# A change to a kernel

A Trainium2 kernel in Tile. Each change is traced through the code before it is run; then its result is given, and at the end why.

## The inputs

From the reference program:

~~~python
D_MODEL = 1024
BATCH = 1
SEQ = 256
DEPTH = 2
N_META = 16
BLOCK_Q = 128
HEAD_DIM = 128
FOX_HEADS = 4
SB_HEADS = 4
FOX_WIDTH = FOX_HEADS * HEAD_DIM
SB_WIDTH = SB_HEADS * HEAD_DIM
LRU_WIDTH = 512
LRU_BLOCKS = 8
LRU_BLOCK_DIM = LRU_WIDTH // LRU_BLOCKS
LRU_C = 8.0
CONV_WIDTH = 4
N_BRANCH = 3
D_FF = 2816
N_EXPERTS = 8
TOP_K = 2
D_FF_EXPERT = 3584
N_DENSE = (DEPTH + 1) // 2
N_MOE = DEPTH // 2
RMS_EPS = 1e-6
NEG = -1e30
SPLIT_SIZES = (3 * FOX_WIDTH, FOX_HEADS, 3 * SB_WIDTH, LRU_WIDTH, LRU_WIDTH, N_BRANCH * D_MODEL)
IN_COLS = 3 * FOX_WIDTH + FOX_HEADS + 3 * SB_WIDTH + 2 * LRU_WIDTH + N_BRANCH * D_MODEL
kernel_name = 'hybrid_fox_stickbreak_rglru_moe'
_drawn_inputs = setup_inputs
def setup_inputs(seed: int = 0) -> dict:
    key = jax.random.key(seed)
    ks = iter(jax.random.split(key, 40))
    f32 = jnp.float32
    def nrm(shape, scale):
        return jax.random.normal(next(ks), shape, f32) * scale
    u = jax.random.uniform(next(ks), (DEPTH, LRU_WIDTH), f32, 0.9, 0.999)
    a_base = u ** (1.0 / LRU_C)
    lru_lambda = jnp.log(a_base) - jnp.log1p(-a_base)
    return {
        'x': nrm((BATCH, SEQ, D_MODEL), 1.0),
        'meta_tokens': nrm((N_META, D_MODEL), 1.0),
        'g_mix': 1.0 + nrm((DEPTH, D_MODEL), 0.02),
        'w_in': nrm((DEPTH, D_MODEL, IN_COLS), D_MODEL ** -0.5),
        'b_forget': 3.0 + nrm((DEPTH, FOX_HEADS), 0.5),
        'b_gate': nrm((DEPTH, N_BRANCH * D_MODEL), 0.02),
        'conv_w': nrm((DEPTH, CONV_WIDTH, LRU_WIDTH), CONV_WIDTH ** -0.5),
        'conv_b': nrm((DEPTH, LRU_WIDTH), 0.02),
        'lru_wa': nrm((DEPTH, LRU_BLOCKS, LRU_BLOCK_DIM, LRU_BLOCK_DIM), LRU_BLOCK_DIM ** -0.5),
        'lru_ba': nrm((DEPTH, LRU_WIDTH), 0.02),
        'lru_wx': nrm((DEPTH, LRU_BLOCKS, LRU_BLOCK_DIM, LRU_BLOCK_DIM), LRU_BLOCK_DIM ** -0.5),
        'lru_bx': nrm((DEPTH, LRU_WIDTH), 0.02),
        'lru_lambda': lru_lambda,
        'w_fox_o': nrm((DEPTH, FOX_WIDTH, D_MODEL), FOX_WIDTH ** -0.5),
        'w_sb_o': nrm((DEPTH, SB_WIDTH, D_MODEL), SB_WIDTH ** -0.5),
        'w_lru_o': nrm((DEPTH, LRU_WIDTH, D_MODEL), LRU_WIDTH ** -0.5),
        'w_out': nrm((DEPTH, D_MODEL, D_MODEL), D_MODEL ** -0.5),
        'g_ffn': 1.0 + nrm((DEPTH, D_MODEL), 0.02),
        'ffn_w_gate': nrm((N_DENSE, D_MODEL, D_FF), D_MODEL ** -0.5),
        'ffn_w_up': nrm((N_DENSE, D_MODEL, D_FF), D_MODEL ** -0.5),
        'ffn_w_down': nrm((N_DENSE, D_FF, D_MODEL), D_FF ** -0.5),
        'router_w': nrm((N_MOE, D_MODEL, N_EXPERTS), D_MODEL ** -0.5),
        'moe_w_gate': nrm((N_MOE, N_EXPERTS, D_MODEL, D_FF_EXPERT), D_MODEL ** -0.5),
        'moe_w_up': nrm((N_MOE, N_EXPERTS, D_MODEL, D_FF_EXPERT), D_MODEL ** -0.5),
        'moe_w_down': nrm((N_MOE, N_EXPERTS, D_FF_EXPERT, D_MODEL), D_FF_EXPERT ** -0.5),
        'g_final': 1.0 + nrm((D_MODEL,), 0.02),
    }
def setup_inputs(seed=0):
    import zlib
    import numpy as np
    out = dict(_drawn_inputs(seed))
    spreads = {}
    factors = {'b_gate': 2.87, 'lru_ba': 12.923, 'lru_bx': 7.556, 'g_final': 7.935}
    for name, (base, spread) in spreads.items():
        noise = np.random.default_rng([zlib.crc32(name.encode()), seed]).standard_normal(out[name].shape)
        drawn = base * np.exp(spread * noise) if base else spread * noise
        out[name] = __import__('jax').numpy.asarray(drawn.astype(out[name].dtype))
    for name, factor in factors.items():
        out[name] = (out[name] * factor).astype(out[name].dtype)
    return out
~~~

## The kernel

This version passes the check below. Parts that the changes do not touch are left out, as marked.

~~~python
import math
from contextlib import ExitStack
import concourse.bass as bass
import concourse.tile as tile
from concourse import mybir
F32 = mybir.dt.float32
F32R = mybir.dt.float32r
BF16 = mybir.dt.bfloat16
I32 = mybir.dt.int32
AF = mybir.ActivationFunctionType
OP = mybir.AluOpType
AX = mybir.AxisListType
PSUM = bass.MemoryType.PSUM
P = 128
D = 1024
KD = D // P
N_META = 16
SEQ = 256
T = N_META + SEQ
DEPTH = 2
HEADS = 4
LT = 4
CONV = 4
FT = 22
NEXP = 8
FE = 3584
FJ = FE // 512
EPS = 1e-6
NEG = -1e30
QSCALE = 128 ** -0.5
UNIT = 2048
HALF = 1024
DENSE_UNITS = 109
EXP_UNITS = 42
UNITS = DENSE_UNITS + NEXP * EXP_UNITS
def expert_order():
    seq = []
    for e0 in range(0, NEXP, 2):
        steps = [("gu", e, j) for e in (e0, e0 + 1) for j in range(FJ)]
        for i, (_, e, j) in enumerate(steps):
            seq.append(("gu", e, j))
            if i:
                seq.append(("d",) + steps[i - 1][1:])
        seq.append(("d",) + steps[-1][1:])
    return seq
_PCOLS = [
# ... lines 47 to 50 left out
POFF = {}
# ... lines 52 to 55 left out
PCOLS = _o
QT = ((0, 16, 416), (16, 128, 272), (144, 128, 0))
class Stream:
    def __init__(self, nc, w, raws, hl, nhl, first, last):
        self.nc, self.w = nc, w
        self.ring = list(raws)
        self.at = 0
        self.hl, self.nhl = hl, nhl
        self.next_dma, self.end = first, last
        self.next_hi = self.next_lo = 2 * first
        self.cur = 2 * first - 1
        self.units, self.halves = {}, {}
        self.pos = 0
    def more(self, *makers):
        n = len(makers)
        self.ring = self.ring[self.at:] + self.ring[:self.at] + list(makers)
        self.at = len(self.ring) - n
        for _ in range(n):
            self.dma()
    def dma(self, halves=False):
        if self.next_dma >= self.end:
            return
        t = self.ring[self.at]()
        self.at = (self.at + 1) % len(self.ring)
        if halves:
            for i in range(2):
                self.nc.sync.dma_start(t[:, i * HALF:(i + 1) * HALF], self.w[self.next_dma][:, i * HALF:(i + 1) * HALF])
        else:
            self.nc.sync.dma_start(t, self.w[self.next_dma])
        self.units[self.next_dma] = t
        self.next_dma += 1
    def high(self):
        h = self.next_hi
        u, s = divmod(h, 2)
        src = self.units[u][:, s * HALF:(s + 1) * HALF]
        hi = self.hl.tile([P, HALF], F32R, name="whi", bufs=self.nhl + 1)
        self.nc.scalar.activation(hi, src, AF.Copy)
        self.halves[h] = [hi, src]
        self.next_hi += 1
    def low(self):
        h = self.next_lo
        hi, src = self.halves[h]
        lo = self.hl.tile([P, HALF], F32R, name="wlo", bufs=self.nhl)
        self.nc.vector.tensor_tensor(lo, src, hi.bitcast(F32), op=OP.subtract)
        self.halves[h] = (hi, lo)
        self.next_lo += 1
        if h % 2:
            del self.units[h // 2]
            self.dma()
    def ahead(self, n):
        while self.next_hi < min(self.cur + n + 1, 2 * self.end):
            self.high()
        while self.next_lo < min(self.cur + n, 2 * self.end):
            self.low()
    def block(self, width):
        if self.pos % HALF == 0:
            self.halves.pop(self.cur, None)
            self.cur += 1
            self.ahead(self.nhl)
        o = self.pos % HALF
        self.pos += width
        hi, lo = self.halves[self.cur]
        return hi[:, o:o + width], lo[:, o:o + width]
def build(tc, nc, A, out, dbg=None):
    ctx = ExitStack()
    with ctx:
        ctx.enter_context(tc.manual_schedule())
        _build(ctx, tc, nc, A, out, dbg or {})
def _build(ctx, tc, nc, A, out, dbg):
    V, S, G, PE = nc.vector, nc.scalar, nc.gpsimd, nc.tensor
    w = A["w"]
    NRAW, NHL, NRAWB, NRAWC = 5, 4, 4, 0
    def units_of(pool, n):
        return [lambda: pool.tile([P, UNIT], F32, name="raw")] * n
    const = ctx.enter_context(tc.tile_pool(name="const", bufs=1))
    rawp = ctx.enter_context(tc.tile_pool(name="rawp", bufs=NRAW))
    hlp = ctx.enter_context(tc.tile_pool(name="hlp", bufs=NHL))
    psum = ctx.enter_context(tc.tile_pool(name="psum", bufs=1, space=PSUM))
    dense = ExitStack()
    late = ctx.enter_context(tc.tile_pool(name="late", bufs=1, side="right"))
    def late_tile(nm):
        return late.tile([P, KD, T], F32R, name=nm)
    def late_unit(nm):
        return lambda: late_tile(nm).rearrange("p c t -> p (c t)")[:, :UNIT].bitcast(F32)
    dn = dense.enter_context(tc.tile_pool(name="dn", bufs=1, side="right"))
    BANKS = {"acc": 3, "s": 2, "t": 2, "o": 1}
    turn = [0, ("acc", "s", "t", "acc", "s", "t", "acc")]
    def wide():
        turn[0] += 1
        return bank(turn[1][turn[0] % len(turn[1])])
    def bank(tag):
        return psum.tile([P, 512], F32, name=tag, bufs=BANKS[tag])
    par = const.tile([P, PCOLS], F32, name="par")
    S.dma_start(par, A["par"])
    hA = dn.tile([P, KD, T], F32, name="hT")
    hT = [hA[:, c, :] for c in range(KD)]
    hsrc = A["hT"].rearrange("p (c t) -> p c t", c=KD)
    nc.sync.dma_start(hA[:, 0:2, :], hsrc[:, 0:2, :])
    st = Stream(nc, w, units_of(rawp, NRAW), hlp, NHL, 0, dbg.get("units", UNITS))
    st.dma(True)
    for c in range(2, KD, 2):
        nc.sync.dma_start(hA[:, c:c + 2, :], hsrc[:, c:c + 2, :])
    for _ in range(NRAW - 1):
        st.dma()
    def pp(name, layer, n, j=0):
        o, c = POFF[name]
        per = c // DEPTH
        return par[:, o + layer * per + j:o + layer * per + j + n]
    ones = const.tile([P, P], F32, name="ones")
    G.memset(ones, 1.0)
    onesr = const.tile([P, P], F32R, name="onesr")
    G.tensor_copy(onesr, ones)
    eps = const.tile([P, 1], F32, name="eps")
    G.memset(eps, EPS)
    warm = const.tile([P, 1], F32, name="warm")
    S.activation(warm, eps, AF.Square)
    ident = const.tile([P, P], F32, name="ident")
    G.memset(ident, 0.0)
    G.affine_select(ident, ident, pattern=[[-1, P]], compare_op=OP.not_equal, fill=1.0, base=0,
                    channel_multiplier=1)
    def mm3(ps, wh, wl, xh, xl, start, stop):
        PE.matmul(ps, lhsT=wh, rhs=xh, start=start, stop=False)
        PE.matmul(ps, lhsT=wh, rhs=xl, start=False, stop=False)
        PE.matmul(ps, lhsT=wl, rhs=xh, start=False, stop=stop)
    def split_to(hi, lo, src):
        S.activation(hi, src, AF.Copy)
        V.tensor_tensor(lo, src, hi.bitcast(F32), op=OP.subtract)
    def log1p_a(x, a, b):
        V.tensor_scalar(a, x, 2.0, None, op0=OP.add)
        V.reciprocal(a, a)
        V.tensor_tensor(a, x, a, op=OP.mult)
        V.tensor_tensor(b, a, a, op=OP.mult)
    def log1p_b(a, b, c, ks=(15, 13, 11, 9, 7, 5, 3, 1)):
        for k in ks:
            if k == 15:
                V.tensor_scalar(c, b, 1.0 / 17, None, op0=OP.mult)
            V.scalar_tensor_tensor(c, c, 1.0 / k, b if k > 1 else a, op0=OP.add, op1=OP.mult)
            if k == 1:
                V.tensor_scalar(c, c, 2.0, None, op0=OP.mult)
    lo_, lc = POFF["lam"]
    c8 = const.tile([P, 2, lc], F32, name="c8")
    def softplus_steps():
        lam = par[:, lo_:lo_ + lc]
        tm = [const.tile([P, lc], F32, name=f"sp{i}") for i in range(4)]
# ... lines 200 to 211 left out
    class Norm:
        def __init__(self, g, layer):
            self.g, self.layer = g, layer
            self.ps = bank("o")
            self.sq = {}
            self.h, self.l = [], []
            self.xs = [late_tile("xh"), late_tile("xl")]
        def split(self, c):
            g = pp(self.g, self.layer, 1, c)
            a, b = (x[:, c, :] for x in self.xs)
            S.activation(a, hT[c], AF.Copy, scale=g)
            V.scalar_tensor_tensor(b, hT[c], g, a.bitcast(F32), op0=OP.mult, op1=OP.subtract)
            self.h.append(a)
            self.l.append(b)
        def square(self, c, last=False):
            sq = dn.tile([P, T], F32, name="sq", bufs=2)
            S.activation(sq, hT[c], AF.Square)
            self.sq[c] = [sq]
            if not last:
                sh = dn.tile([P, T], F32R, name="sqh", bufs=2)
                sl = dn.tile([P, T], F32R, name="sql", bufs=2)
                split_to(sh, sl, sq)
                self.sq[c] = [sh, sl]
        def sums(self, c):
            q = self.sq.pop(c)
            for i, x in enumerate(q):
                PE.matmul(self.ps[:, :T], lhsT=ones if len(q) == 1 else onesr, rhs=x, start=c == 0 and i == 0,
                          stop=c == KD - 1 and i == len(q) - 1)
        def rstd(self):
            r = dn.tile([P, T], F32, name="rstd", bufs=2)
            S.activation(r, self.ps[:, :T], AF.Sqrt, bias=eps, scale=1.0 / D)
            V.reciprocal(r, r)
            return r
    def gemm(x, n, a, kn, t0=0):
        for k in range(kn):
            wh, wl = st.block(P)
            mm3(a[:, :n], wh, wl, x.h[k][:, t0:t0 + n], x.l[k][:, t0:t0 + n], k == 0, k == kn - 1)
        return a
    class Pair:
        def __init__(self, h, l):
            self.h, self.l = h, l
    def mixer(layer, nm, head_start, tile_done):
        q0 = 0 if layer == 0 else N_META
        NQ = T - q0
        qts = [q for q in QT if q[0] >= q0]
        mxa, mx = ExitStack(), ExitStack()
        with mxa:
            wa = mxa.enter_context(tc.tile_pool(name=f"mixa{layer}", bufs=2, side="right"))
            wk = mx.enter_context(tc.tile_pool(name=f"mix{layer}", bufs=2, side="right"))
            lw = wk.tile([P, 2 * LT * P], F32, name="lw", bufs=1)
            S.dma_start(lw, A["lruw"][layer])
            one_row = wk.tile([P, T], F32, name="one_row", bufs=1)
            G.memset(one_row, 1.0)
            maskF = wk.tile([P, 432], F32, name="maskF", bufs=1)
            maskS = wk.tile([P, 432], F32, name="maskS", bufs=1)
# ... lines 267 to 277 left out
            def take(**need):
                while any(free[k] < n for k, n in need.items()):
                    yield
                for k, n in need.items():
                    free[k] -= n
            def give(**had):
                for k, n in had.items():
                    free[k] += n
            def tick():
                while ready and len(active) < 4:
                    active.append(ready.pop(0))
                for g in list(active):
                    try:
                        next(g)
                    except StopIteration:
                        active.remove(g)
            def col_tile(t0):
                return gemm(nm, T - t0, bank("acc"), KD, t0)
            wfg = wk.tile([P, KD, HEADS], F32, name="wfg", bufs=1)
            cT = wk.tile([HEADS, T], F32, name="cT", bufs=1)
            ct = wk.tile([P, 3, HEADS], F32, name="ct", bufs=1)
            V.tensor_tensor(wfg, pp("wf", layer, 32).rearrange("p (k h) -> p k h", h=HEADS),
                            pp("g_mix", layer, 8)[:, :, None].to_broadcast([P, KD, HEADS]), op=OP.mult)
            def forget():
                yield
                f = bank("t")
                for k in range(KD):
                    PE.matmul(f[:HEADS, :T], lhsT=wfg[:, k, :], rhs=hT[k], start=k == 0, stop=k == KD - 1)
                yield
                fa = wk.tile([P, LT, T], F32, name="lr", bufs=1)
# ... lines 308 to 321 left out
                p = bank("t")
                for i, (t0, nq, c0) in enumerate(QT):
                    if t0 >= q0:
                        PE.matmul(p[:nq, i * HEADS:(i + 1) * HEADS], lhsT=cT[:, t0:t0 + nq],
                                  rhs=ident[:HEADS, :HEADS], start=True, stop=True)
                for i, (t0, nq, c0) in enumerate(QT):
                    if t0 >= q0:
                        V.tensor_copy(ct[:nq, i, :], p[:nq, i * HEADS:(i + 1) * HEADS])
                decay.append(True)
            def head(kind, h, q, k, v, aoh, aol):
                fox = kind == "fox"
# ... lines 333 to 345 left out
                vn = wk.tile([P, 3 * P], F32, name="vn", bufs=3)
# ... lines 347 to 352 left out
                p = wk.tile([P, 432], F32, name="p")
                if fox:
                    mp = bank("t")
                    PE.matmul(mp[:, :T], lhsT=ident[:HEADS, h:h + 1].to_broadcast([HEADS, P]), rhs=cT, start=True, stop=True)
                    mc = wk.tile([P, 432], F32, name="z")
# ... lines 358 to 361 left out
                    red = wk.tile([P, 8], F32, name="red")
# ... lines 363 to 386 left out
                else:
                    z = wk.tile([P, 432], F32, name="z")
# ... lines 389 to 423 left out
                t1 = wk.tile([P, 384], F32, name="t1")
                t0_ = wk.tile([16, T], F32, name="t0")
# ... lines 426 to 435 left out
            def lru(xp, xg, dst):
                u = wk.tile([P, LT, T], F32, name="lu", bufs=1)
# ... lines 438 to 443 left out
                r = wk.tile([P, LT, T], F32, name="lr", bufs=1)
                gi = wk.tile([P, LT, T + CONV - 1], F32, name="lx", bufs=1)[:, :, :T]
                sg = wk.tile([P, LT, T], F32, name="lsg", bufs=1)
# ... lines 447 to 490 left out
            def ao_tiles(nm_):
                return [(wa.tile([P, T], F32R, name=f"{nm_}h{h}", bufs=1), wa.tile([P, T], F32R, name=f"{nm_}l{h}", bufs=1))
                        for h in range(HEADS)]
# ... lines 494 to 497 left out
            def attention(kind):
                nonlocal rstd
                held = []
                def evac(a, n_, h, kv):
                    t = wk.tile([P, T], F32, name=n_, bufs=3)
                    if n_ == "q":
                        V.scalar_tensor_tensor(t[:, :NQ], a[:, :NQ], QSCALE, rstd[:, q0:], op0=OP.mult, op1=OP.mult)
                    else:
                        V.tensor_tensor(t if kind == "fox" else t[:, ::-1], a[:, :T], rstd, op=OP.mult)
                    kv.append(t)
                    if n_ == "v":
                        ready.append(head(kind, h, *kv, *ao[kind][h]))
                for h in range(HEADS):
                    kv = []
                    for n_ in ("q", "k", "v"):
                        t0 = q0 if n_ == "q" else 0
                        a = gemm(nm, T - t0, bank("acc") if rstd is not None else wide(), KD, t0)
                        held.append((a, n_, h, kv))
                        if rstd is None:
                            rstd = head_start(len(held) - 1)
                            if rstd is not None:
                                ready.append(forget())
                        if rstd is not None:
                            for x in held:
                                evac(*x)
# ... lines 523 to 525 left out
            if layer == 0:
                ready.append(softplus_steps())
            attention("sb")
            xp = wk.tile([P, LT, CONV - 1 + T], F32, name="lx", bufs=1)
            xg = wk.tile([P, LT, T], F32, name="lxg", bufs=1)
# ... lines 531 to 535 left out
            for c in range(LT):
                a = col_tile(q0)
                V.tensor_tensor(xg[:, c, :NQ], a[:, :NQ], rstd[:, q0:], op=OP.mult)
                if c == 0:
                    ready.append(lru(xp, xg, ao["lru"]))
                tick()
            mg = [wa.tile([P, T], F32, name=f"mg{c}", bufs=1) for c in range(KD)]
            mp_ = Pair([], [])
            def merged(c, step):
                if step == 0:
                    b_, i_ = ("fox", "sb")[c // HEADS], c % HEADS
                    mp_.h.append(wa.tile([P, T], F32R, name=f"{b_}h{i_}", bufs=1))
                    mp_.l.append(wa.tile([P, T], F32R, name=f"{b_}l{i_}", bufs=1))
                    S.activation(mp_.h[c][:, :NQ], mg[c][:, :NQ], AF.Copy)
                else:
                    V.tensor_tensor(mp_.l[c][:, :NQ], mg[c][:, :NQ], mp_.h[c][:, :NQ].bitcast(F32), op=OP.subtract)
            for bi, b in enumerate(("fox", "sb", "lru")):
# ... lines 553 to 558 left out
                src = Pair([x[0] for x in ao[b]], [x[1] for x in ao[b]])
                acc = wide if b == "lru" else (lambda: bank("acc"))
                for c in range(KD):
                    a = gemm(nm, NQ, acc(), KD, q0)
                    if layer == 1 and bi == 2 and c == KD - 1:
                        st.more(late_unit("xh"), late_unit("xl"))
                    g = wa.tile([P, T], F32, name="g")
                    V.tensor_tensor(g[:, :NQ], a[:, :NQ], rstd[:, q0:], op=OP.mult)
                    if bi == 2 and c:
                        merged(c - 1, 0)
                    tick()
                    y = gemm(src, NQ, acc(), HEADS)
                    S.activation(g[:, :NQ], g[:, :NQ], AF.Sigmoid, bias=pp("b_gate", layer, 1, bi * KD + c))
                    if bi == 2 and c:
                        merged(c - 1, 1)
                    if bi == 0:
                        V.tensor_tensor(mg[c][:, :NQ], y[:, :NQ], g[:, :NQ], op=OP.mult)
                    else:
                        V.tensor_tensor(g[:, :NQ], y[:, :NQ], g[:, :NQ], op=OP.mult)
                        V.tensor_tensor(mg[c][:, :NQ], mg[c][:, :NQ], g[:, :NQ], op=OP.add)
            if layer == 1:
                st.more(late_unit("lt"))
            merged(KD - 1, 0)
            merged(KD - 1, 1)
# ... lines 583 to 586 left out
    def norm_steps(nm):
        def done(c):
            if c:
                nm.split(c - 1)
                nm.square(c - 1)
            if c > 1:
                nm.sums(c - 2)
            if c == KD - 1:
                nm.split(c)
                nm.square(c, last=True)
        def finish(i=0):
            nm.sums(KD - 2)
            nm.sums(KD - 1)
            return nm.rstd()
        return done, finish
    def ffn(nm, head_start, tile_done):
        fx = ExitStack()
        with fx:
            wk = fx.enter_context(tc.tile_pool(name="ffn", bufs=2, side="right"))
            hid = Pair([], [])
            rstd = None
            held = None
            def hidden(step):
                if held is None:
                    return
                f, s = held
                if step == 0:
                    hid.h.append(wk.tile([P, T], F32R, name=f"hh{f}", bufs=1))
                    hid.l.append(wk.tile([P, T], F32R, name=f"hl{f}", bufs=1))
                    S.activation(hid.h[f], s, AF.Copy)
                else:
                    V.tensor_tensor(hid.l[f], s, hid.h[f].bitcast(F32), op=OP.subtract)
            for f in range(FT):
                g_ = gemm(nm, T, wide(), KD)
                if rstd is None:
                    rstd = head_start()
                g = wk.tile([P, T], F32, name="g")
                s = wk.tile([P, T], F32, name="s")
# ... lines 625 to 633 left out
            for c in range(KD):
                a = gemm(hid, T, wide(), FT)
                g = wk.tile([P, T], F32, name="g")
                V.tensor_tensor(g, a[:, :T], rstd, op=OP.mult)
# ... lines 638 to 640 left out
    n0.split(0)
    st.high()
    st.low()
    for c in range(1, KD):
        n0.split(c)
    def first_sums(i):
        if i < 4:
            n0.square(2 * i)
            n0.square(2 * i + 1)
        if i:
            n0.sums(2 * i - 2)
            n0.sums(2 * i - 1)
        return n0.rstd() if i == 4 else None
    n1 = None
    def mk(name, layer):
        hold = {}
        def done(c):
            if c == 0:
                hold["n"] = Norm(name, layer)
                hold["s"] = norm_steps(hold["n"])
            hold["s"][0](c)
        return hold, done
    em = {}
    def before_last():
        rb = ctx.enter_context(tc.tile_pool(name="rawb", bufs=NRAWB))
        me = em["pool"] = ctx.enter_context(tc.tile_pool(name="moe_early", bufs=1))
        em["rawb"] = rb
        st.more(*units_of(rb, NRAWB))
        em["nh"] = me.tile([P, 2, D], F32R, name="nh")
        em["nl"] = me.tile([P, 2, D], F32R, name="nl")
        em["acc"] = [[me.tile([P, 512], F32, name=f"hacc{t}{d}") for d in range(2)] for t in range(2)]
        em["sqs"] = me.tile([P, 256], F32, name="sqs")
        em["ssq8"] = me.tile([P, 2, 4], F32, name="ssq8")
        tri = me.tile([P, P], BF16, name="tri")
        oneb = me.tile([P, P], BF16, name="oneb")
        lower = me.tile([P, NEXP, NEXP], F32, name="lower")
        slots = me.tile([P, P], F32, name="slots")
        G.affine_select(tri, ones, pattern=[[1, P]], compare_op=OP.is_gt, fill=0.0, base=0, channel_multiplier=-1)
        G.tensor_copy(oneb, ones)
        G.affine_select(lower, ones[:, :64].rearrange("p (a b) -> p a b", a=NEXP), pattern=[[1, NEXP], [-1, NEXP]],
                        compare_op=OP.is_gt, fill=0.0, base=0, channel_multiplier=0)
        G.iota(slots, pattern=[[1, P]], base=0, channel_multiplier=0, allow_small_or_imprecise_dtypes=True)
        for k_, v_ in (("tri", tri), ("oneb", oneb), ("lower", lower), ("slots", slots)):
            em[k_] = v_
        rg = em["rg"] = me.tile([P, KD, NEXP], F32, name="rg")
        o, c = POFF["router"]
        V.tensor_tensor(rg, par[:, o:o + c].rearrange("p (k e) -> p k e", e=NEXP),
                        pp("g_ffn", 1, 8)[:, :, None].to_broadcast([P, KD, NEXP]), op=OP.mult)
        turn[1] = ("acc", "s")
    def by_tokens(c):
        if c == 0:
            em["lg"] = [bank("t") for _ in range(2)]
        if c % 2 == 0:
            em["tp"] = bank("o")
        p = em["tp"].rearrange("p (t c f) -> p t c f", t=2, c=2)
        for t in range(2):
            tok = hT[c][:, N_META + t * P:N_META + (t + 1) * P]
            PE.matmul(em["lg"][t][:, :NEXP], lhsT=tok, rhs=em["rg"][:, c, :], start=c == 0, stop=c == KD - 1)
            PE.transpose(p[:, t, c % 2, :], tok, ident)
        if c % 2:
            d = slice((c - 1) * P, (c + 1) * P)
            split_to(em["nh"][:, :, d], em["nl"][:, :, d], em["tp"].rearrange("p (t f) -> p t f", t=2))
            for t in range(2):
                a = part(t, c)
                G.tensor_tensor(a, em["nh"][:, t, d].bitcast(F32), em["nl"][:, t, d].bitcast(F32), op=OP.add)
    def part(t, c):
        return em["acc"][t][c // 4][:, (c // 2 % 2) * 256:(c // 2 % 2 + 1) * 256]
    def squares(c):
        for t in range(2):
            S.activation(em["sqs"], part(t, c), AF.Square, accum_out=em["ssq8"][:, t, c // 2:c // 2 + 1])
    def last_done(c):
        if c:
            by_tokens(c - 1)
            if c > 3 and c % 2 == 0:
                squares(c - 3)
        if c == KD - 1:
            squares(c - 2)
            by_tokens(c)
            squares(c)
    h1, d1 = mk("g_ffn", 0)
    mixer(0, n0, first_sums, d1)
    if dbg.get("stop") != "mix0":
        h2, d2 = mk("g_mix", 1)
        ffn(h1["n"], h1["s"][1], d2)
    if not dbg.get("stop"):
        mixer(1, h2["n"], h2["s"][1], last_done)
    if dbg.get("dump"):
        for c in range(KD):
            nc.sync.dma_start(out[:, c * T:(c + 1) * T], hT[c])
        dense.close()
        return
    dense.close()
    mo = ctx.enter_context(tc.tile_pool(name="moe", bufs=2))
    NH, NL, acc = em["nh"], em["nl"], em["acc"]
    tri, oneb, lower, slots = em["tri"], em["oneb"], em["lower"], em["slots"]
    def one(shape, dt, nm):
        return mo.tile(shape, dt, name=nm, bufs=1)
    more = []
    if NRAWC:
        more = units_of(ctx.enter_context(tc.tile_pool(name="rawc", bufs=NRAWC)), NRAWC)
        st.more(*more)
    L = one([P, 2, NEXP], F32, "L")
    for t in range(2):
        V.tensor_copy(L[:, t, :], em["lg"][t][:, :NEXP])
    big = [P, 2, NEXP, NEXP]
    gt, eq = one(big, F32, "gt"), one(big, F32, "eq")
    Lj = L[:, :, None, :].to_broadcast(big)
    Le = L[:, :, :, None].to_broadcast(big)
    V.tensor_tensor(gt, Lj, Le, op=OP.is_gt)
    V.tensor_tensor(eq, Lj, Le, op=OP.is_equal)
    V.tensor_tensor(eq, eq, lower[:, None].to_broadcast(big), op=OP.mult)
    V.tensor_tensor(gt, gt, eq, op=OP.add)
    sel = one([P, 2, NEXP], F32, "sel")
    selb = one([P, 2, NEXP], BF16, "selb")
    V.tensor_reduce(sel, gt, axis=AX.X, op=OP.add)
    V.tensor_scalar(selb, sel, 2.0, None, op0=OP.is_lt)
    V.tensor_scalar(sel, sel, 2.0, None, op0=OP.is_lt)
    pp_ = bank("o")
    PE.matmul(pp_[:, 0:8], lhsT=tri, rhs=selb[:, 0, :], start=True, stop=True)
    PE.matmul(pp_[:, 8:16], lhsT=oneb, rhs=selb[:, 0, :], start=True, stop=False)
    PE.matmul(pp_[:, 8:16], lhsT=tri, rhs=selb[:, 1, :], start=False, stop=True)
    PE.matmul(pp_[:, 16:24], lhsT=oneb, rhs=selb[:, 0, :], start=True, stop=False)
    PE.matmul(pp_[:, 16:24], lhsT=oneb, rhs=selb[:, 1, :], start=False, stop=True)
    pos = one([P, 2, NEXP], F32, "pos")
    V.scalar_tensor_tensor(pos, pp_[:, :16].rearrange("p (t e) -> p t e", t=2), 1.0, sel, op0=OP.add, op1=OP.mult)
    V.tensor_scalar(pos, pos, -1.0, None, op0=OP.add)
    OH = {}
    def onehot(pair):
        OH[pair] = [mo.tile([P, 2, P], F32R, name=f"oh{t}", bufs=2) for t in range(2)]
        for i in range(2):
            for t in range(2):
                e = 2 * pair + i
                V.tensor_scalar(OH[pair][t][:, i, :], slots, pos[:, t, e:e + 1], None, op0=OP.is_equal)
    xgh = one([P, KD, 2 * P], F32R, "xgh")
    xgl = one([P, KD, 2 * P], F32R, "xgl")
    def gather(pair, c2, tag):
        p = bank(tag)
        for c in range(2):
            cc = 2 * c2 + c
            for i, src in enumerate((NH, NL)):
                for t in range(2):
                    PE.matmul(p[:, c * 256:(c + 1) * 256], lhsT=src[:, t, cc * P:(cc + 1) * P],
                              rhs=OH[pair][t], start=i + t == 0, stop=i + t == 2)
        for c in range(2):
            cc = 2 * c2 + c
            g = pp("g_ffn", 1, 1, cc)
            S.activation(xgh[:, cc, :], p[:, c * 256:(c + 1) * 256], AF.Copy, scale=g)
        for c in range(2):
            cc = 2 * c2 + c
            g = pp("g_ffn", 1, 1, cc)
            V.scalar_tensor_tensor(xgl[:, cc, :], p[:, c * 256:(c + 1) * 256], g, xgh[:, cc, :].bitcast(F32),
                                   op0=OP.mult, op1=OP.subtract)
    ssq = one([P, 2], F32, "ssq")
    comb = one([P, 2, NEXP], F32, "comb")
    mx_ = one([P, 2], F32, "mx")
    rs = one([P, NEXP], F32, "rs")
    cnt = one([P, 1], F32, "cnt")
    cnti = one([P, 1], I32, "cnti")
    V.tensor_reduce(cnt, pp_[:, 16:24], axis=AX.X, op=OP.max)
    onehot(0)
    V.tensor_reduce(ssq, em["ssq8"], axis=AX.X, op=OP.add)
    S.activation(ssq, ssq, AF.Sqrt, bias=eps, scale=1.0 / D)
    V.reciprocal(ssq, ssq)
    for c2 in range(4):
        gather(0, c2, ("acc", "s")[c2 % 2])
    V.tensor_copy(cnti, cnt)
    def token_weights():
        for t in range(2):
            V.tensor_scalar(L[:, t, :], L[:, t, :], ssq[:, t:t + 1], None, op0=OP.mult)
        V.tensor_reduce(mx_, L, axis=AX.X, op=OP.max)
        V.tensor_tensor(comb, L, mx_[:, :, None].to_broadcast([P, 2, NEXP]), op=OP.subtract)
        S.activation(comb, comb, AF.Exp)
        V.tensor_tensor(comb, comb, sel, op=OP.mult)
        V.tensor_reduce(mx_, comb, axis=AX.X, op=OP.add)
        V.reciprocal(mx_, mx_)
        V.tensor_tensor(comb, comb, mx_[:, :, None].to_broadcast([P, 2, NEXP]), op=OP.mult)
    def slot_rms(pair):
        p = bank("o")
        for i in range(2):
            for t in range(2):
                PE.matmul(p[:, i:i + 1], lhsT=OH[pair][t][:, i, :].bitcast(F32), rhs=ssq[:, t:t + 1], start=t == 0, stop=t == 1)
        V.tensor_copy(rs[:, 2 * pair:2 * pair + 2], p[:, :2])
    def transpose_h(h, dst):
        p = bank("acc")
        for b in range(4):
            PE.transpose(p[:, b * P:(b + 1) * P], h[:, b * P:(b + 1) * P], ident)
        split_to(dst[0], dst[1], p)
    def slots_by_token(e, oht):
        p = bank("o")
        for t in range(2):
            PE.transpose(p[:, t * P:(t + 1) * P], OH[e // 2][t][:, e % 2, :].bitcast(F32), ident)
        S.activation(oht, p[:, :256], AF.Copy)
    def scatter(e, oht, yh, yl, t, d, tag="o"):
        p = bank(tag)
        cs = slice(d * 512, (d + 1) * 512)
        PE.matmul(p, lhsT=oht[:, t * P:(t + 1) * P], rhs=yh[:, cs], start=True, stop=False)
        PE.matmul(p, lhsT=oht[:, t * P:(t + 1) * P], rhs=yl[:, cs], start=False, stop=True)
        V.scalar_tensor_tensor(acc[t][d], p, comb[:, t, e:e + 1], acc[t][d], op0=OP.mult, op1=OP.add)
    def experts(st, first):
        hid, dn_, oht = {}, {}, {}
        pending = []
        if not first:
            onehot(0)
            for c2 in range(4):
                gather(0, c2, ("acc", "s")[c2 % 2])
        slot_rms(0)
        def hidden(e, j):
            if (e, j) in hid and hid[e, j][2] is not None:
                h = hid[e, j][2]
                hid[e, j][2] = None
                transpose_h(h, hid[e, j])
        last = None
        for n, (kind, e, j) in enumerate(expert_order()):
            so = (e % 2) * P
            ev = slice(e, e + 1)
            if kind == "gu":
                gu = []
                for m in range(2):
                    a = bank(("acc", "s")[m])
                    for k in range(KD):
                        if k == 4 and m == 0 and pending:
                            pending.pop(0)()
                        if k == 0 and m == 1 and last:
                            hidden(*last)
                        if k == 4 and m == 1 and pending:
                            pending.pop(0)()
                        wh, wl = st.block(512)
                        mm3(a, xgh[:, k, so:so + P], xgl[:, k, so:so + P], wh, wl, k == 0, k == KD - 1)
                    gu.append(a)
                s = mo.tile([P, 512], F32, name="es")
                S.activation(s, gu[0], AF.Silu, scale=rs[:, ev])
                V.scalar_tensor_tensor(s, gu[1], rs[:, ev], s, op0=OP.mult, op1=OP.mult)
                hid[e, j] = [mo.tile([P, 512], F32R, name="eh"), mo.tile([P, 512], F32R, name="el"), s]
                last = (e, j)
                if first and n == 0:
                    token_weights()
                if first and n == 5:
                    load_count()
                if e % 2 and j == FJ - 2 and e + 1 < NEXP:
                    onehot(e // 2 + 1)
                continue
            if e % 2 and j == FJ - 1:
                hidden(e, j)
                if e + 1 < NEXP:
                    for c2 in range(4):
                        gather(e // 2 + 1, c2, ("s", "acc")[c2 % 2])
                    slot_rms(e // 2 + 1)
            if j == 0:
                dn_[e] = [bank("t"), bank("t")]
                oht[e] = mo.tile([P, 2 * P], F32R, name="oht", bufs=1)
                pending.append(lambda e=e: slots_by_token(e, oht[e]))
            hh, hl, _ = hid.pop((e, j))
            for k in range(4):
                for a in dn_[e]:
                    wh, wl = st.block(512)
                    mm3(a, hh[:, k * P:(k + 1) * P], hl[:, k * P:(k + 1) * P], wh, wl, j == k == 0,
                        j == FJ - 1 and k == 3)
            if j == FJ - 1:
                yh = mo.tile([P, D], F32R, name="yh", bufs=1)
                yl = mo.tile([P, D], F32R, name="yl", bufs=1)
                for i, a in enumerate(dn_[e]):
                    split_to(yh[:, i * 512:(i + 1) * 512], yl[:, i * 512:(i + 1) * 512], a)
                if e == NEXP - 1:
                    S.activation(mx_, ssq, AF.Sqrt)
                tags = ("o", "acc", "acc", "acc") if e == NEXP - 1 else ("o",) * 4
                for i in range(4):
                    pending.append(lambda e=e, yh=yh, yl=yl, t=i // 2, d=i % 2, g=tags[i]:
                                   scatter(e, oht[e], yh, yl, t, d, g))
        while pending:
            pending.pop(0)()
    gfin = [None, None]
    def g_final():
        o = POFF["g_final"][0]
        for d in range(2):
            gfin[d] = bank("s")
            for c in range(4):
                PE.matmul(gfin[d][:, c * P:(c + 1) * P], lhsT=par[:, o + 4 * d + c:o + 4 * d + c + 1].to_broadcast([P, P]),
                          rhs=ident, start=True, stop=True)
    loaded = []
    def load_count():
        loaded.append(nc.values_load(cnti[0:1, 0:1], min_val=0, max_val=SEQ,
                                     skip_runtime_bounds_check_because="a count of at most SEQ tokens"))
    experts(st, True)
    most = loaded[0]
    with tc.If(most > P):
        V.tensor_scalar(pos, pos, -float(P), None, op0=OP.add)
        ring = units_of(rawp, NRAW) + units_of(em["rawb"], NRAWB) + [late_unit(n) for n in ("xh", "xl", "lt")] + more
        again = Stream(nc, w, ring, hlp, NHL, DENSE_UNITS, UNITS)
        for _ in ring:
            again.dma()
        experts(again, False)
    g_final()
    scratch = mo.tile([P, 512], F32, name="es")
    s4 = one([P, 2, 2], F32, "s4")
    for t in range(2):
        for d in range(2):
            S.activation(scratch, acc[t][d], AF.Square, accum_out=s4[:, t, d:d + 1])
    for t in range(2):
        V.tensor_tensor(ssq[:, t:t + 1], s4[:, t, 0:1], s4[:, t, 1:2], op=OP.add)
        S.activation(ssq[:, t:t + 1], ssq[:, t:t + 1], AF.Sqrt, bias=eps, scale=1.0 / D)
        V.reciprocal(ssq[:, t:t + 1], ssq[:, t:t + 1])
        for d in range(2):
            cs = slice(d * 512, (d + 1) * 512)
            V.scalar_tensor_tensor(acc[t][d], acc[t][d], ssq[:, t:t + 1], gfin[d], op0=OP.mult, op1=OP.mult)
            nc.sync.dma_start(out[t * P:(t + 1) * P, cs], acc[t][d])
def lay_out(inp, units=UNITS):
    import numpy as np
# ... lines 948 to 952 left out
    def put(name, a):
        o, c = POFF[name]
        par[:a.shape[0], o:o + c] = a
    def feat(a):
        a = a.reshape(DEPTH, -1, P)
        return a.reshape(-1, P).T
# ... lines 959 to 969 left out
    put("g_final", x["g_final"].reshape(KD, P).T)
    put("router", x["router_w"][0].reshape(KD, P, NEXP).transpose(1, 0, 2).reshape(P, -1))
    lruw = np.zeros((DEPTH, P, 2, LT, P), f32)
    for i, n in enumerate(("lru_wa", "lru_wx")):
        for b in range(2):
            lruw[:, b * 64:(b + 1) * 64, i, :, b * 64:(b + 1) * 64] = \
# ... lines 976 to 979 left out
    def emit(blk):
        u, o = pos
        if u < units:
            n = blk.shape[1]
            w[u, :, o:o + n] = blk
        pos[1] += blk.shape[1]
        if pos[1] == UNIT:
            pos[0] += 1
            pos[1] = 0
    def cols(m, c0, width=P):
        for k in range(m.shape[0] // P):
            emit(m[k * P:(k + 1) * P, c0:c0 + width])
    base = {"fox": 0, "sb": 1540}
    for layer in range(DEPTH):
        wi = x["w_in"][layer]
        for b in ("fox", "sb", "lru"):
            if b == "lru":
                for c in range(2 * LT):
                    cols(wi, 3076 + c * P)
            else:
                for hd in range(HEADS):
                    for j in range(3):
# ... lines 1002 to 1015 left out
    if units > DENSE_UNITS:
        for kind, e, j in expert_order():
            if kind == "gu":
                cols(x["moe_w_gate"][0, e], j * 512, 512)
                cols(x["moe_w_up"][0, e], j * 512, 512)
            else:
                for k in range(4 * j, 4 * j + 4):
                    emit(x["moe_w_down"][0, e, k * P:(k + 1) * P])
        assert pos == [UNITS, 0], pos
    return {"w": w, "hT": hT, "par": par, "lruw": lruw}
def kernel(**inputs):
    import numpy as np
    import concourse.bacc as bacc
    from concourse.bass_utils import run_bass_kernel_spmd
    arrays = lay_out(inputs)
    nc = bacc.Bacc("TRN2", target_bir_lowering=False, num_devices=1)
    A = {k: nc.dram_tensor(k, a.shape, mybir.dt.from_np(a.dtype), kind="ExternalInput").ap() for k, a in arrays.items()}
    o = nc.dram_tensor("out", (SEQ, D), F32, kind="ExternalOutput").ap()
    with tile.TileContext(nc) as tc:
        build(tc, nc, A, o)
    r = run_bass_kernel_spmd(nc, [arrays], core_ids=[0])
    return r.results[0]["out"].reshape(1, SEQ, D)
~~~

## The check

Each version is built for the chip and then run in the instruction-level simulator with its race detector on. The run must end, and the outputs must be finite and agree with the reference within bounds. A version can fail by a data race, a semaphore race, a deadlock, NaN or inf, wrong values, a read of memory that it has not written, or a refusal by the build. The simulator fills memory that was never written with NaN and refuses most reads of bytes that still belong to an earlier tile. Tile gives a tile its slot at its first write; tiles of one tag take their slots in the order in which the code first writes them, while other ready work may be reordered; a deadlock over slots is found when the kernel is built.

## Change 1, to the kernel above

~~~diff
--- before.py
+++ after.py
@@ -124,7 +124,7 @@
 def _build(ctx, tc, nc, A, out, dbg):
     V, S, G, PE = nc.vector, nc.scalar, nc.gpsimd, nc.tensor
     w = A["w"]
-    NRAW, NHL, NRAWB, NRAWC = 5, 4, 4, 0
+    NRAW, NHL, NRAWB, NRAWC = 5, 4, 4, 2
     def units_of(pool, n):
         return [lambda: pool.tile([P, UNIT], F32, name="raw")] * n
     const = ctx.enter_context(tc.tile_pool(name="const", bufs=1))
@@ -161,9 +161,9 @@
         o, c = POFF[name]
         per = c // DEPTH
         return par[:, o + layer * per + j:o + layer * per + j + n]
-    ones = const.tile([P, P], F32, name="ones")
+    ones = dn.tile([P, P], F32, name="ones")
     G.memset(ones, 1.0)
-    onesr = const.tile([P, P], F32R, name="onesr")
+    onesr = dn.tile([P, P], F32R, name="onesr")
     G.tensor_copy(onesr, ones)
     eps = const.tile([P, 1], F32, name="eps")
     G.memset(eps, EPS)
@@ -669,7 +669,7 @@
         em["nh"] = me.tile([P, 2, D], F32R, name="nh")
         em["nl"] = me.tile([P, 2, D], F32R, name="nl")
         em["acc"] = [[me.tile([P, 512], F32, name=f"hacc{t}{d}") for d in range(2)] for t in range(2)]
-        em["sqs"] = me.tile([P, 256], F32, name="sqs")
+        em["sqs"] = dn.tile([P, 256], F32, name="sqs")
         em["ssq8"] = me.tile([P, 2, 4], F32, name="ssq8")
         tri = me.tile([P, P], BF16, name="tri")
         oneb = me.tile([P, P], BF16, name="oneb")
@@ -682,7 +682,7 @@
         G.iota(slots, pattern=[[1, P]], base=0, channel_multiplier=0, allow_small_or_imprecise_dtypes=True)
         for k_, v_ in (("tri", tri), ("oneb", oneb), ("lower", lower), ("slots", slots)):
             em[k_] = v_
-        rg = em["rg"] = me.tile([P, KD, NEXP], F32, name="rg")
+        rg = em["rg"] = dn.tile([P, KD, NEXP], F32, name="rg")
         o, c = POFF["router"]
         V.tensor_tensor(rg, par[:, o:o + c].rearrange("p (k e) -> p k e", e=NEXP),
                         pp("g_ffn", 1, 8)[:, :, None].to_broadcast([P, KD, NEXP]), op=OP.mult)
@@ -730,20 +730,19 @@
         dense.close()
         return
     dense.close()
-    mo = ctx.enter_context(tc.tile_pool(name="moe", bufs=2))
+    mo = ctx.enter_context(tc.tile_pool(name="moe", bufs=1))
     NH, NL, acc = em["nh"], em["nl"], em["acc"]
     tri, oneb, lower, slots = em["tri"], em["oneb"], em["lower"], em["slots"]
     def one(shape, dt, nm):
         return mo.tile(shape, dt, name=nm, bufs=1)
-    more = []
-    if NRAWC:
-        more = units_of(ctx.enter_context(tc.tile_pool(name="rawc", bufs=NRAWC)), NRAWC)
-        st.more(*more)
+    more = units_of(ctx.enter_context(tc.tile_pool(name="rawc", bufs=NRAWC)), NRAWC)
+    st.more(*more)
     L = one([P, 2, NEXP], F32, "L")
     for t in range(2):
         V.tensor_copy(L[:, t, :], em["lg"][t][:, :NEXP])
     big = [P, 2, NEXP, NEXP]
-    gt, eq = one(big, F32, "gt"), one(big, F32, "eq")
+    es = mo.tile([P, 512], F32, name="es")
+    gt, eq = (es[:, i * P:(i + 1) * P].rearrange("p (t a b) -> p t a b", t=2, a=NEXP) for i in range(2))
     Lj = L[:, :, None, :].to_broadcast(big)
     Le = L[:, :, :, None].to_broadcast(big)
     V.tensor_tensor(gt, Lj, Le, op=OP.is_gt)
@@ -766,7 +765,7 @@
     V.tensor_scalar(pos, pos, -1.0, None, op0=OP.add)
     OH = {}
     def onehot(pair):
-        OH[pair] = [mo.tile([P, 2, P], F32R, name=f"oh{t}", bufs=2) for t in range(2)]
+        OH[pair] = [mo.tile([P, 2, P], F32R, name=f"oh{t}") for t in range(2)]
         for i in range(2):
             for t in range(2):
                 e = 2 * pair + i
@@ -830,11 +829,13 @@
         for t in range(2):
             PE.transpose(p[:, t * P:(t + 1) * P], OH[e // 2][t][:, e % 2, :].bitcast(F32), ident)
         S.activation(oht, p[:, :256], AF.Copy)
-    def scatter(e, oht, yh, yl, t, d, tag="o"):
+    def split_y(ys, y):
+        ys += [mo.tile([P, 512], F32R, name=n) for n in ("yh", "yl")]
+        split_to(*ys, y)
+    def scatter(e, oht, ys, t, d, tag="o"):
         p = bank(tag)
-        cs = slice(d * 512, (d + 1) * 512)
-        PE.matmul(p, lhsT=oht[:, t * P:(t + 1) * P], rhs=yh[:, cs], start=True, stop=False)
-        PE.matmul(p, lhsT=oht[:, t * P:(t + 1) * P], rhs=yl[:, cs], start=False, stop=True)
+        for i in range(2):
+            PE.matmul(p, lhsT=oht[:, t * P:(t + 1) * P], rhs=ys[i], start=i == 0, stop=i == 1)
         V.scalar_tensor_tensor(acc[t][d], p, comb[:, t, e:e + 1], acc[t][d], op0=OP.mult, op1=OP.add)
     def experts(st, first):
         hid, dn_, oht = {}, {}, {}
@@ -845,10 +846,10 @@
                 gather(0, c2, ("acc", "s")[c2 % 2])
         slot_rms(0)
         def hidden(e, j):
-            if (e, j) in hid and hid[e, j][2] is not None:
-                h = hid[e, j][2]
-                hid[e, j][2] = None
-                transpose_h(h, hid[e, j])
+            if len(hid.get((e, j), ())) == 1:
+                h = hid[e, j]
+                h += [mo.tile([P, 512], F32R, name=n) for n in ("eh", "el")]
+                transpose_h(h[0], h[1:])
         last = None
         for n, (kind, e, j) in enumerate(expert_order()):
             so = (e % 2) * P
@@ -858,19 +859,17 @@
                 for m in range(2):
                     a = bank(("acc", "s")[m])
                     for k in range(KD):
-                        if k == 4 and m == 0 and pending:
+                        if k in (3, 6) and pending:
                             pending.pop(0)()
                         if k == 0 and m == 1 and last:
                             hidden(*last)
-                        if k == 4 and m == 1 and pending:
-                            pending.pop(0)()
                         wh, wl = st.block(512)
                         mm3(a, xgh[:, k, so:so + P], xgl[:, k, so:so + P], wh, wl, k == 0, k == KD - 1)
                     gu.append(a)
                 s = mo.tile([P, 512], F32, name="es")
                 S.activation(s, gu[0], AF.Silu, scale=rs[:, ev])
                 V.scalar_tensor_tensor(s, gu[1], rs[:, ev], s, op0=OP.mult, op1=OP.mult)
-                hid[e, j] = [mo.tile([P, 512], F32R, name="eh"), mo.tile([P, 512], F32R, name="el"), s]
+                hid[e, j] = [s]
                 last = (e, j)
                 if first and n == 0:
                     token_weights()
@@ -889,23 +888,25 @@
                 dn_[e] = [bank("t"), bank("t")]
                 oht[e] = mo.tile([P, 2 * P], F32R, name="oht", bufs=1)
                 pending.append(lambda e=e: slots_by_token(e, oht[e]))
-            hh, hl, _ = hid.pop((e, j))
+            _, hh, hl = hid.pop((e, j))
             for k in range(4):
                 for a in dn_[e]:
                     wh, wl = st.block(512)
                     mm3(a, hh[:, k * P:(k + 1) * P], hl[:, k * P:(k + 1) * P], wh, wl, j == k == 0,
                         j == FJ - 1 and k == 3)
             if j == FJ - 1:
-                yh = mo.tile([P, D], F32R, name="yh", bufs=1)
-                yl = mo.tile([P, D], F32R, name="yl", bufs=1)
-                for i, a in enumerate(dn_[e]):
-                    split_to(yh[:, i * 512:(i + 1) * 512], yl[:, i * 512:(i + 1) * 512], a)
-                if e == NEXP - 1:
+                fin = e == NEXP - 1
+                if fin:
                     S.activation(mx_, ssq, AF.Sqrt)
-                tags = ("o", "acc", "acc", "acc") if e == NEXP - 1 else ("o",) * 4
-                for i in range(4):
-                    pending.append(lambda e=e, yh=yh, yl=yl, t=i // 2, d=i % 2, g=tags[i]:
-                                   scatter(e, oht[e], yh, yl, t, d, g))
+                tags = ("o", "acc", "acc", "acc") if fin else ("o",) * 4
+                for d in range(2):
+                    ys = []
+                    if d == 0:
+                        split_y(ys, dn_[e][d])
+                    else:
+                        pending.append(lambda ys=ys, y=dn_[e][d]: split_y(ys, y))
+                    for t in range(2):
+                        pending.append(lambda e=e, ys=ys, t=t, d=d, g=tags[2 * d + t]: scatter(e, oht[e], ys, t, d, g))
         while pending:
             pending.pop(0)()
     gfin = [None, None]
~~~

### Trace

1. Hunks in order.
- `NRAWC` 0→2: new pool `rawc`, 2 × 8 KiB per partition; the ring grows from 12 makers to 14.
- `ones`, `onesr` move from `const` to `dn`.
- `sqs` and `rg` move from `me` to `dn`.
- `mo` default `bufs` 2→1: tags `es`, `eh`, `el`, `oh0`, `oh1` get one slot each.
- `st.more(*more)` becomes unconditional.
- `gt`, `eq` become columns 0:128 and 128:256 of an `es` tile.
- `onehot` loses `bufs=2`.
- `split_y` is new; `yh`, `yl` become [P,512]; `scatter` takes `ys`.
- `hidden` allocates `eh`, `el` itself.
- Pending pops move to `k in (3, 6)`: four per gu step instead of two.
- `hid` list order becomes `[s, hh, hl]`.
- At j = 6 the d=0 split is immediate; five items are queued.

2. Is a tile moved to `dn` used after `dense.close()`? `ones`: the copy into `onesr`, `Norm.sums`, the two `affine_select`s and the copy in `before_last`. `rg`: `by_tokens`. `sqs`: `squares`. Both are called from `last_done` inside `mixer(1, ...)`. The call of `before_last` is left out; `last_done` needs `em`, so it also runs inside the mixer. After the close the code uses `tri`, `oneb`, `ident`, `eps`, which stay in `me` and `const`.

3. Space after `dense.close()`, in bytes per partition. `mo` before: gt+eq 1024, oh 4096, xg 16384, es 4096, eh+el 8192, oht 1024, yh+yl 8192, sum 43008. After: oh 2048, xg 16384, es 2048, eh+el 4096, oht 1024, yh+yl 4096, sum 29696. Saved 13312; the moves out of `const` and `me` save 512+512+1024+256 = 2304. `rawc` adds 16384. Net +768. Total: rawp 40960, hlp 9×4096 = 36864, late 3×8704 = 26112, rawb 32768, nh+nl 16384, acc 8192, tri/oneb/lower/slots 1280, `mo` 29696, rawc 16384: 208640, plus small tiles, `ident` 512 and `par`. The Trainium skill, SBUF — State Buffer, gives about 208 KiB usable, leaving about 4,200. `PCOLS` is left out, so the sum cannot be finished. From `before_last` to the end of the dense phase, 1280 bytes of `me` tags and 1024 of `const` only change sides.

4. `gt`/`eq` in `es`: 2×8×8 = 128 columns each, disjoint, both written by `tensor_tensor` before the `add`; both start at partition 0. The last read, `tensor_reduce(sel, gt)`, precedes the first `s` write under tag `es`.

5. Step order per pair (e0, e1): gu(e0,0), gu(e0,1), d(e0,0), gu(e0,2), …, gu(e0,6), d(e0,5), gu(e1,0), d(e0,6), gu(e1,1), d(e1,0), …, gu(e1,6), d(e1,5), d(e1,6).

6. Does one `es` slot suffice? `s` of (e,j) is read by `transpose_h` in `hidden(*last)` at `k == 0 and m == 1` of the next gu, and that gu writes its own `s` only after the m loop. For (e1,6), `hidden(e, j)` at d(e1,6) reads it. At the next pair's gu(e0',0), `hid.get(last)` is already popped, length 0, so nothing repeats. The final `scratch` follows every reader.

7. One `eh`/`el` slot? `hidden(0,0)` runs in gu(0,1) and d(0,0) follows at once; `hidden(0,1)` runs in gu(0,2), after d(0,0). At the tail: `hidden(1,5)` in gu(1,6), d(1,5), `hidden(1,6)`, d(1,6). Each pair is consumed before the next is allocated, and `_, hh, hl` always unpacks three entries.

8. One `oh` slot? `onehot(pair+1)` runs at the end of gu(e1,5). Readers of `OH[pair]`: `gather`, `slot_rms`, and `slots_by_token(e1)`, queued at d(e1,0). The queue: d(e0,6) adds scatter(t0,d0), scatter(t1,d0), split(d1), scatter(t0,d1), scatter(t1,d1). gu(e1,1) pops four. d(e1,0) appends `slots_by_token(e1)`. gu(e1,2) pops the fifth scatter at m=0,k=3 and `slots_by_token(e1)` at k=6. That is three gu steps before gu(e1,5), so the old one-hot has no later reader.

9. `oht` has one slot. `oht[e1]` is created at d(e1,0) while scatter(e0,t1,d1) is queued, but the slot is given at the first write, in `slots_by_token(e1)`, which pops after that scatter. Across pairs: d(e1,6) queues five, gu(e0',0) pops four, gu(e0',1) pops one, then d(e0',0) allocates. The ordering holds in both cases.

10. `yh`/`yl`, one slot each. The d=0 split is read by two scatters, then the d=1 split pops, then two scatters; the next expert's immediate split comes six or more steps later. `ys=ys` binds a fresh list per d, and FIFO order fills the d=1 list before its scatters. Shapes: `rhs` [128,512], `p` [128,512], added into `acc[t][d]`. For e=7 the `while pending` loop drains in the same order, `tags[2*d+t]` giving o, acc, acc, acc.

11. The deferred read of `dn_[e][1]`: can tag `t` (2 banks) be rewritten first? The next `bank("t")` pair comes at d(e1,0). The split pops as item three, at m=1,k=3 of gu(e1,1), before d(e1,0). Across pairs it pops in gu(e0',0), and d(e0',0) is two steps on. `gather` uses `s` and `acc`, `slot_rms` uses `o`, so nothing between touches `t`.

12. Neighbours of the new pops. At m=1 two `acc` tiles are live (`gu[0]` and the transpose), of three. Pops inside an open group use bank `o`, a different bank, so no first-matmul clear hits the group. On VectorE the scatter's `scalar_tensor_tensor` waits for PE matmuls that need `ys` and `oht`, both emitted earlier. On ScalarE the deferred split reads a closed group. The second scatter waits for bank `o` until the earlier VectorE read. `comb` is written at n=0, long before the first scatter. All waits point backward in program order.

13. Ring. `more` rotates the ring, sets `at` to 12, and issues two DMAs into fresh `rawc` slots; `at` wraps to 0, the oldest maker. Each later `dma()` follows the last `low()` of the oldest unit, so the maker reused is the freed one, and unit order is unchanged. The tag name `raw` is already used in two pools. In the `If`, `again` issues 14 DMAs over 5+4+3+2 slots, all freed when the first stream ended. `onehot(0)` there follows `slots_by_token(7)`, and `pending` starts empty.

14. Weighing. No ordering, slot or value fault appears in the printed lines. The riskiest new access is the deferred `split_y(ys, y)` on the second `t` bank; `if k in (3, 6) and pending` closes it by draining four items per gu step. The open risk is space: a net 768 bytes more, with about 4,200 left for `par`, `ident` and small tiles, which would be a build refusal. The small moves into `dn` reduce exactly that peak. The forecast is a pass, with refusal for space as the next most likely result.

Verdict before the run: it passes the check (chance of passing: 77 in 100).

### Result

The version passed the check.

## Why change 1 passed

A near version deadlocked:

~~~text
DeadlockException: Deadlock detected!
Tile es_8808 (needed by I-8810, InstTensorTensor from kernel.py::749) is waiting for a slot of tag 'es' (without tag= or offset=, a tile's tag is its name) of pool 'moe' (bufs=1); all of that tag's slots are held by es_8807.
Tile raw_8909 (needed by I-8910, InstDMACopy from kernel.py::84) is waiting for a slot of tag 'raw' (without tag= or offset=, a tile's tag is its name) of pool 'rawp' (bufs=5); all of that tag's slots are held by raw_8110, raw_8185, raw_8259, raw_8328, raw_8708.
If the tiles on a line above must be live at the same time, raise bufs= for their tag or give some of them another tag.
[cut]
~~~

From that version to this one:

~~~diff
--- before.py
+++ after.py
@@ -742,6 +742,6 @@
         V.tensor_copy(L[:, t, :], em["lg"][t][:, :NEXP])
     big = [P, 2, NEXP, NEXP]
-    gt, eq = (mo.tile([P, 512], F32, name="es")[:, i * P:(i + 1) * P].rearrange("p (t a b) -> p t a b", t=2, a=NEXP)
-              for i in range(2))
+    es = mo.tile([P, 512], F32, name="es")
+    gt, eq = (es[:, i * P:(i + 1) * P].rearrange("p (t a b) -> p t a b", t=2, a=NEXP) for i in range(2))
     Lj = L[:, :, None, :].to_broadcast(big)
     Le = L[:, :, :, None].to_broadcast(big)
@@ -847,8 +847,8 @@
         slot_rms(0)
         def hidden(e, j):
-            if (e, j) in hid and hid[e, j][2] is not None:
-                h = hid[e, j][2]
-                hid[e, j][2] = None
-                transpose_h(h, hid[e, j])
+            if len(hid.get((e, j), ())) == 1:
+                h = hid[e, j]
+                h += [mo.tile([P, 512], F32R, name=n) for n in ("eh", "el")]
+                transpose_h(h[0], h[1:])
         last = None
         for n, (kind, e, j) in enumerate(expert_order()):
@@ -870,5 +870,5 @@
                 S.activation(s, gu[0], AF.Silu, scale=rs[:, ev])
                 V.scalar_tensor_tensor(s, gu[1], rs[:, ev], s, op0=OP.mult, op1=OP.mult)
-                hid[e, j] = [mo.tile([P, 512], F32R, name="eh"), mo.tile([P, 512], F32R, name="el"), s]
+                hid[e, j] = [s]
                 last = (e, j)
                 if first and n == 0:
@@ -889,5 +889,5 @@
                 oht[e] = mo.tile([P, 2 * P], F32R, name="oht", bufs=1)
                 pending.append(lambda e=e: slots_by_token(e, oht[e]))
-            hh, hl, _ = hid.pop((e, j))
+            _, hh, hl = hid.pop((e, j))
             for k in range(4):
                 for a in dn_[e]:
~~~

With `mo` at `bufs=1`, every tag of that pool holds one live tile, so each tile must have its last reader before the next tile of its tag is first written. The tightest place is `gt` and `eq`, which are live together: `V.tensor_tensor(gt, gt, eq, op=OP.add)` reads both. The line `es = mo.tile([P, 512], F32, name="es")` makes a single tile, and the two names are its columns 0:128 and 128:256, so one slot holds both.

The near version put the `tile()` call inside the generator over `range(2)`, which makes two tiles of tag `es`. The message shows `es_8808`, needed by the `InstTensorTensor` I-8810, waiting for the only slot, held by `es_8807`. These are `eq` and `gt`: counting on from the hunk that starts at line 742, line 749 of the near version is `V.tensor_tensor(eq, Lj, Le, op=OP.is_equal)`, the first write of `eq`. `gt` is released only after the add and the reduce, and the add needs `eq`, which has no slot. The stuck `raw_8909` likely follows: `tc.manual_schedule()` keeps the `low` reads of the `rawp` units behind the write of `eq` on VectorE.

The rule comes from the message: tiles of one tag live at the same time need that many `bufs`. In the original kernel `gt` and `eq` had separate tags. Tile finds this cycle while building, so no program exists to reach a chip. The simulator pass settles nothing about the chip (not run).

The trace in hindsight. The slot checks, steps 4 and 6 to 11, decided it. Step 4 covers the line that matters, though it never said that one shared tile is what avoids a slot cycle.

Step 8 is false in two details. "The fifth scatter" is the fifth queued item and the fourth scatter, since the queue holds four scatters and one split. Its list of readers omits `slots_by_token(e0)`, which is queued at d(e0,0) and runs earlier. Its conclusion holds: the last reader pops in gu(e1,2), three gu steps before gu(e1,5). Step 10's "six or more steps later" is true: 13 or 15 steps.

The sums of step 3 stand, including 1024+256 = 1280. 

Steps 2 and 3 rested on left-out lines (`before_last`'s call, `PCOLS`); the pass settles both, including space.

To carry over. When a pool drops to `bufs=1` and two operands are packed under one tag, check that they are slices of a single `tile()` call. A `tile()` inside a generator or Python loop makes one tile per trip, and if these share a tag that has one slot, two of them that one instruction reads cannot both hold it: the first write of the second gets no slot.
